# A change to a kernel

A Trainium2 kernel in raw Bass. Each change is traced through the code before it is run; then its result is given, and at the end why.

## The inputs

From the reference program:

~~~python
D_MODEL = 1024
BATCH = 1
SEQ = 512
DEPTH = 2
N_META = 16
D_MIX = D_MODEL
D_CONV = D_MIX // 2
CONV_WIDTH = 31
N_HEADS = 8
HEAD_DIM = 64
D_ATTN = N_HEADS * HEAD_DIM
N_IDX_HEADS = 8
IDX_DIM = 64
TOPK_MAX = 256
ROPE_THETA = 10000.0
Q_BLOCK = 64
POS_BLOCK = 128
LN_EPS = 1e-5
IDX_SCALE = IDX_DIM ** -0.5
IDX_W_SCALE = N_IDX_HEADS ** -0.5
DEEPNORM_ALPHA = (2.0 * DEPTH) ** 0.25
DEEPNORM_BETA = (8.0 * DEPTH) ** -0.25
IN_SIZES = [D_CONV, D_CONV, D_CONV, D_ATTN, D_ATTN, D_ATTN, D_ATTN,
            N_IDX_HEADS * IDX_DIM, IDX_DIM, N_IDX_HEADS]
D_IN = sum(IN_SIZES)
IN_SPLITS = [sum(IN_SIZES[:i + 1]) for i in range(len(IN_SIZES) - 1)]
DEPTH_2 = 1
GRID_W = 64
N_Q_HEADS = 8
N_KV_HEADS = 2
GQA_GROUP = N_Q_HEADS // N_KV_HEADS
ATTN_WIDTH = N_Q_HEADS * HEAD_DIM
KV_WIDTH = N_KV_HEADS * HEAD_DIM
Q_BLOCK_2 = 128
AXIAL_DIM = HEAD_DIM // 2
CHUNK = 128
N_GROUPS = 8
GMLP_WIDTH = 512
GROUP_DIM = GMLP_WIDTH // N_GROUPS
N_BRANCHES = 2
EPS = 1e-6
def setup_inputs(seed=0):
    out = dict(first_inputs(seed))
    for name, value in second_inputs(seed + 1).items():
        if name != "x":
            out[name + "_2"] = value
    return out
def setup_inputs(seed=0):
    import zlib
    import numpy as np
    out = dict(_drawn_inputs(seed))
    spreads = {}
    factors = {'conv_b': 8.0,
     'conv_ln_g': 8.0,
     'conv_ln_b': 8.0,
     'post_ln_g': 3.804,
     'post_ln_b': 3.414,
     'q_gain_2': 22.035,
     'k_gain_2': 8.0,
     'ln_v_gain_2': 23.06,
     'ln_v_bias_2': 57.509,
     'b_spatial_2': 22.08,
     'b_merge_2': 8.0}
    for name, (base, spread) in spreads.items():
        noise = np.random.default_rng([zlib.crc32(name.encode()), seed]).standard_normal(out[name].shape)
        drawn = base * np.exp(spread * noise) if base else spread * noise
        out[name] = __import__('jax').numpy.asarray(drawn.astype(out[name].dtype))
    for name, factor in factors.items():
        out[name] = (out[name] * factor).astype(out[name].dtype)
    return out
~~~

## The kernel

This version passes the check below. Parts that the changes do not touch are left out, as marked.

~~~python
from contextlib import ExitStack
import numpy as np
import concourse.bass as bass
from concourse import mybir
ALU = mybir.AluOpType
ACT = mybir.ActivationFunctionType
F32 = mybir.dt.float32
F32R = mybir.dt.float32r
BF16 = mybir.dt.bfloat16
P = 128
D = 1024
KD = D // P
SEQ = 512
META = 16
L = META + SEQ
# ... lines 16 to 18 left out
CT = DC // P
# ... lines 20 to 22 left out
DEPTH = 2
ALPHA = (2.0 * DEPTH) ** 0.25
LN_EPS = 1e-5
EPS = 1e-6
# ... lines 27 to 36 left out
END = [s + n for s, n in zip(START, SIZE)]
# ... lines 38 to 54 left out
def weight_stream():
# ... lines 56 to 65 left out
    def output(l, tiles):
        for n in range(2):
            for half in range(2):
                blocks.append(((l, "wo", n, half), BLOCK, (l, "wo", n, tiles[-1])))
            uses.extend((l, "wo", n, t) for t in tiles)
    def early_output(l, tiles):
        blocks.append(((l, "wo", 0, 0), BLOCK, (l, "wo", 0, 4, "conv")))
        blocks.append(((l, "wo", 1, 0), BLOCK, (l, "wo", 1, 3, "conv")))
        for n in range(2):
            blocks.append(((l, "wo", n, 1), BLOCK, (l, "wo", n, 4)))
        for n in range(2):
            uses.extend((l, "wo", n, t) for t in tiles if (n, t) < (1, 3) and t < 4)
        uses.extend([(l, "wo", 0, 4, "conv"), (l, "wo", 1, 4, "conv"), (l, "wo", 1, 3, "conv"), (l, "wo", 1, 3),
                     (l, "wo", 0, 4), (l, "wo", 1, 4)])
# ... lines 80 to 90 left out
    for l in range(DEPTH):
# ... lines 92 to 99 left out
        gates(l, "zc")
# ... lines 101 to 104 left out
    halves(l, "q", range(4))
    for name in ("vin", "u", "gb"):
        halves(l, name, range(4))
    pairs(l, "ga")
    for c in range(0, 2 * KD, 2):
        blocks.append(((l, "gm", c), BLOCK, (l, "gm", c + 1)))
        uses.extend([(l, "gm", c), (l, "gm", c + 1)])
    for d in (0, 4):
        for name in ("yb", "ya"):
            blocks.append(((l, name, d), BLOCK, (l, name, d + 3)))
        uses.extend((l, name, d + i) for i in range(4) for name in ("yb", "ya"))
    output(l, range(4))
    return blocks, uses
BLOCKS, USES = weight_stream()
NUMBER = {key: n for n, (key, _, _) in enumerate(BLOCKS)}
SPLIT_AT = {}
for _n in range(RING, len(BLOCKS)):
    _at = USES.index(BLOCKS[_n - RING][2]) + 1
    if USES[_at] in SPLIT_AT and USES[_at][1] != "wo":
        _at += 1
    SPLIT_AT.setdefault(USES[_at], []).append(_n)
V_CONVW = 0
V_CONVB = V_CONVW + DEPTH * TAP_COUNT * CT
V_CLNG = V_CONVB + DEPTH * CT
V_CLNB = V_CLNG + DEPTH * CT
V_BMERGE = V_CLNB + DEPTH * CT
V_BSPAT = V_BMERGE + 2 * KD
V_COUNT = V_BSPAT + GROUPS
def attention_items(l):
    return [(t, hd) for t in query_tiles(l) for hd in range(HEADS)]
BESIDE_INDEX = (("a", 2), ("g", 2), ("a", 3), ("g", 3))
# ... lines 136 to 160 stand in the diff
    TAPS += [(0, 11 + _i), (1, _i)]
TAPS += [(1, tap) for tap in range(TAP_COUNT - 11, TAP_COUNT)]
TAPS += [(2, tap) for tap in range(15)]
for _i in range(TAP_COUNT - 15):
# ... lines 165 to 179 stand in the diff
    first = TAPS_AHEAD
    for i, count in enumerate(TAPS_BY_ITEM):
        todo["dve"][i].append(("taps", first, first + count))
        first += count
    for t, i, forth, back in CONV_AT[l]:
# ... lines 185 to 193 stand in the diff
    for j, t in enumerate(tiles[:-1]):
        i = (j + 1) * HEADS + 1
        todo["dve_middle"][i].append(("y", "attn", t))
        todo["act"][i].append(("hi", "attn", t))
        todo["pool"][i + 1].append(("lo", "attn", t))
    for i, j, key in SPLITS_AT[l]:
        todo["act"][i].append(("split", NUMBER[(l, *key)], 0))
        todo["act"][j].append(("split", NUMBER[(l, *key)], 1))
        todo["pool"][j].append(("weights", NUMBER[(l, *key)]))
    for i, part, t, buf in OUTPUT_AT[l]:
        todo["pe"][i].append(("wo", part, t, buf))
        todo["dve"][i + 1].append(("residual", part, t))
    for t, i in POST_AT[l]:
        todo["dve"][i].append(("aggregate", t))
        todo["pool"][i].append(("deviation", "post", t))
        todo["dve"][i + 1].append(("post", t))
        if l == DEPTH - 1:
            todo["act"][i + 1].append(("square", t))
# ... lines 212 to 218 stand in the diff
Y_SLOT = {"attn": 0, "conv": 1}
SHIFT_USES = [(l, name, c) for l in range(DEPTH)
              for name, c in [("g", 0), ("g", 1)] + [("qi", c) for c in range(CT)] + [("ki", 0), ("g", 2), ("g", 3)]
              + [(name, c) for name in ("q", "k") for c in range(CT)]]
SHIFT_AT = {use: n for n, use in enumerate(SHIFT_USES)}
class Signal:
    def __init__(self, sem, counted):
        self.sem = sem
        self.counted = counted
        self.steps = {}
    def mark(self, step):
        assert step not in self.steps, step
        self.steps[step] = len(self.steps) + 1
        return self.sem
    def at(self, step):
        if self.counted is None:
            return 1
        return self.counted[step]
def build(nc, io, counted):
    with ExitStack() as ctx:
        signals = {}
        known_bufs = counted["psum"] if counted else None
        psum_of = {}
        def signal(name):
            s = Signal(ctx.enter_context(nc.semaphore(name)), counted[name] if counted else None)
            signals[name] = s
            return s
        where = [1152]
        def sb(name, shape, dtype=F32, at=None):
            size = 2 if dtype == BF16 else 4
            n = size
            for s in shape[1:]:
                n *= s
            n = -(-n // 32) * 32
            offset = where[0] if at is None else at
            if at is None:
                where[0] += n
            return nc.alloc_sbuf_tensor_at(name, shape, dtype, offset=offset)
        whi = [sb(f"w_hi{i}", [P, BLOCK], F32R) for i in range(RING)]
        RAW_AT = where[0]
        raw = [sb(f"w_raw{i}", [P, BLOCK]) for i in range(RING)]
        wlo = [sb(f"w_lo{i}", [P, BLOCK], F32R, at=RAW_AT + 4 * BLOCK * i) for i in range(RING)]
        xhi = sb("x_hi", [P, KD, L], F32R)
        xlo = sb("x_lo", [P, KD, L], F32R)
        H_AT = where[0]
        h = sb("h", [P, 5, D])
        ident = sb("ident", [P, P])
        COS_AT = where[0]
        cos = sb("cos", [P, L])
        sin = sb("sin", [P, L])
        vec = sb("vec", [P, V_COUNT])
        bmerge = sb("b_merge_half", [P, 2 * KD])
        widx = sb("w_idx", [P, 4, HEADS])
        stats = sb("stats", [P, 5, 2, 6])
        meanvar = sb("meanvar", [P, 5, 2])
        veps = sb("var_eps", [P, 16])
        rstd = sb("rstd", [P, 16])
        squares = sb("qk_squares", [P, 4, 10])
        unit = sb("qk_unit", [P, 4, 10])
        minus_half = sb("minus_half", [P, 16])
        top8 = sb("top8", [P, 4, 8])
        nmax = sb("neg_max", [P, 4])
        psums = sb("prob_sums", [P, 4])
        rsums = sb("prob_rsums", [P, 4])
        BLOCK2_AT = where[0]
        U_AT = where[0]
        u = sb("u", [P, CT, 560])
        ACC_AT = where[0]
        acc = sb("conv_acc", [P, CT, L])
        ln_g = sb("post_ln_g", [P, D], at=ACC_AT)
        ln_b = sb("post_ln_b", [P, D], at=ACC_AT + 4 * D)
        assert 2 * D <= CT * L
        zc = sb("zc", [P, CT, L])
        QI_AT = where[0]
        qi = sb("q_idx", [P, CT, L])
        za = sb("za", [P, CT, L], at=QI_AT)
        Q_AT = where[0]
        q = sb("q", [P, CT, L])
        relu = [sb(f"relu{i}", [P, L], at=Q_AT + 4 * L * i) for i in range(8)]
        K_AT = where[0]
        k = sb("k", [P, CT, L])
        xt0 = sb("x_first", [P, KD, L], at=Q_AT)
        hn = [sb("h_normed0", [P, D], at=K_AT + 4 * D), sb("h_normed1", [P, D], at=where[0])]
        v = sb("v", [P, 5, DC])
        XS_AT = where[0]
        xs = [sb(f"shifted{i}", [P, L]) for i in range(4)]
        cnorm = [None] + [sb(f"conv_normed{t}", [P, DC], at=XS_AT + 2048 * (t - 1)) for t in MAIN]
        SC_AT = where[0]
        score = sb("score", [P, SCORES])
        pt = [sb("probs_t0", [P, 640], at=SC_AT), sb("probs_t1", [P, 640], at=SC_AT + 2560),
              sb("probs_t2", [P, SEQ], at=U_AT + 128), sb("probs_t3", [P, SEQ], at=U_AT + 4 * 560 + 128)]
        pt_meta = [pt[0][0:META, SEQ:SEQ + P], pt[1][0:META, SEQ:SEQ + P],
                   sb("probs_t2_meta", [P, P], at=U_AT + 8 * 560 + 128)[0:META, :],
                   sb("probs_t3_meta", [P, P], at=U_AT + 8 * 560 + 640)[0:META, :]]
        square = sb("square", [P, D], at=SC_AT)
        KI_AT = where[0]
        ki = sb("k_idx", [P, L])
        mask = sb("mask", [P, SCORES + 16], BF16)
# ... lines 317 to 325 left out
        gain = sb("norm_gain", [P, D], at=SL_AT)
        square_early = sb("square_early", [P, D], BF16, at=TH_AT)
# ... lines 328 to 370 left out
        fgain = sb("final_gain", [P, D], at=H_AT)
        bank = {x: ctx.enter_context(nc.psum_tensor(f"psum_{x}", [P, 2, 512], F32)) for x in "ABCD"}
        def psum(use):
            name, first = known_bufs[use] if known_bufs else ("A", 0)
# ... lines 375 to 389 left out
        dve_took = signal("dve_took")
# ... lines 391 to 393 left out
        exp_made = signal("exp_made")
# ... lines 395 to 413 left out
        pool_step = signal("pool_step")
        set_up = signal("set_up")
        normed = signal("normed")
        TAKEN_BY_DVE = {"za", "zc", "fwd", "S", "wo", "xT", "vmix", "gmT", "ya", "yb", "qkT"}
        def taken(use):
            if use[1] in ("O", "O2"):
                return y_made.sem, y_made.at((use[0], "attn", use[2]))
# ... lines 421 to 423 left out
        extras = {l: attention_extras(l) for l in range(DEPTH)}
# ... lines 425 to 427 left out
        def _(sp):
            def load_weights(n):
                key, width, _ = BLOCKS[n]
# ... lines 431 to 439 left out
            def load_post_ln(l):
                sp.wait_ge(psum_full.sem, psum_full.at((l, "fwd", 4)))
                sp.dma_start(ln_g[:, :], row(io["post_ln_g"][l], D)).then_inc(ln_loaded, 16)
                sp.dma_start(ln_b[:, :], row(io["post_ln_b"][l], D)).then_inc(ln_loaded, 16)
            def load_block2():
                sp.wait_ge(psum_full.sem, psum_full.at((DEPTH - 1, "fwd", 4)))
                for dst, src in (
                    (c2[:, :, :], io["axial_cos"]), (s2[:, :, :], io["axial_sin"]),
                    (qg[:, :], row(io["q_gain_2"][0], HD)), (kg[:, :], row(io["k_gain_2"][0], HD)),
                    (fgain[:, :], row(io["final_gain_2"], D)),
                ):
                    sp.dma_start(dst, src).then_inc(block2_loaded, 16)
                sp.wait_ge(y_made.sem, y_made.at((DEPTH - 1, "conv", 4)))
                sp.dma_start(gain[:, :], row(io["norm_gain_2"][0], D)).then_inc(gain_loaded, 16)
# ... lines 454 to 487 left out
        def _(act):
# ... lines 489 to 510 left out
            def shift_buffer(use):
                n = SHIFT_AT[use]
                if n >= 4:
# ... lines 514 to 516 left out
                    elif before[1] in ("q", "k"):
# ... lines 518 to 521 left out
            def take_channels(l, name, c):
                use = (l, name, c)
                first = META if l and name in ("q", "qi") else 0
                ps, _ = halves(use, first)
# ... lines 526 to 529 left out
                elif name == "g":
                    buf = shift_buffer(use)
                    act.activation(pair(buf[:, :]), ps, ACT.Tanh, scale=0.5).then_inc(act_took.mark(use), 1)
                else:
                    dst = {"qi": qi, "q": q, "k": k}[name]
                    if name == "qi" and l == 1 and c == 0:
                        act.wait_ge(y_made.sem, y_made.at((0, "attn", 4)))
# ... lines 537 to 546 left out
            def take_index_keys(l):
                use = (l, "ki", 0)
                ps, _ = halves(use, 0)
# ... lines 550 to 576 left out
            def gate_tanh(l, name, c, half):
                use = (l, name, c, half)
                a, b = column_halves(META if l else 0)[half]
                if l == 1 and name == "zc":
                    act.wait_ge(y_made.sem, y_made.at((0, "conv", 4)))
                act.activation({"za": za, "zc": zc}[name][:, c, a:b], full(use)[:, 0, 0:b - a], ACT.Tanh, scale=0.5) \
# ... lines 583 to 591 left out
            def exps(l, i):
                t, hd = items[l][i]
                n = SIZE[t]
                act.wait_ge(dve_took.sem, dve_took.at((l, "S", t, hd)))
                act.activation(e[i % 4][0:n, 0:END[t]], e[i % 4][0:n, 0:END[t]], ACT.Exp, scale=-1.0,
                               bias=nmax[0:n, i % 4:i % 4 + 1],
                               accum_out=psums[0:n, i % 4:i % 4 + 1]).then_inc(exp_made.mark((l, i)), 1)
            def take_probs_t(l, i):
# ... lines 600 to 604 left out
                if t == 0:
                    act.activation(dst[0:META, 0:n], bank["A"][0:META, 0, 0:n], ACT.Copy).then_inc(act_took.mark(use), 1)
                elif t < 4:
                    act.activation(dst[:, 0:t * P + n], bank["A"][:, 0, 0:t * P + n], ACT.Copy) \
                        .then_inc(act_took.mark(use), 1)
                else:
                    act.activation(dst[:, 0:t * P], bank["A"][:, 0, 0:t * P], ACT.Copy)
                    act.activation(pt_meta[i % 4][:, 0:n], bank["B"][0:META, 1, 0:n], ACT.Copy) \
                        .then_inc(act_took.mark(use), 1)
            def y_hi(l, part, t):
                c = 0 if part == "conv" else CT
                j = Y_SLOT[part]
                act.wait_ge(y_made.sem, y_made.at((l, part, t)))
                act.activation(xhi[:, c:c + CT, START[t]:END[t]], yt[j][:, :, 0:SIZE[t]], ACT.Copy) \
                    .then_inc(hi_made.mark((l, part, t)), 1)
            def pair_meta(step, pair_, ks, n):
                act.activation(pair_[:, ks, 0:n], xhi[:, ks, 0:n], ACT.Copy)
                act.activation(pair_[:, ks, 32:32 + n], xlo[:, ks, 0:n], ACT.Copy) \
                    .then_inc(meta_paired.mark(step), 1)
            def conv_affine(l, t):
                use = (l, "back", t)
                ps = full(use)
                if t - 2 in query_tiles(l):
                    act.wait_ge(y_made.sem, y_made.at((l, "conv", t - 2)))
                n = SIZE[t]
                for c in range(CT):
                    at = l * CT + c
                    got = act.activation(sl[t % 2][:, c, 0:n], ps[:, 0, c * P:c * P + n], ACT.Identity,
                                         scale=vec[:, V_CLNG + at:V_CLNG + at + 1], bias=vec[:, V_CLNB + at:V_CLNB + at + 1])
                got.then_inc(act_took.mark(use), 1)
                act.wait_ge(act_took.sem, act_took.at(use))
                act.activation(th[t % 2][:, :, 0:n], sl[t % 2][:, :, 0:n], ACT.Tanh, scale=0.5) \
                    .then_inc(exp_made.mark((l, "tanh", t)), 1)
            def x_hi(l, t):
                use = (l, "xT", t)
                ps = full(use)
                n = SIZE[t]
                act.activation(xhi[:, :, START[t]:END[t]],
                               ps[:, :, :].rearrange("p a (k n) -> p (a k) n", n=P)[:, :, 0:n], ACT.Copy) \
                    .then_inc(hi_made.mark((l, "x", t)), 1)
            def squares(t, dst):
                l = DEPTH - 1
                act.wait_ge(normed.sem, normed.at((l, "h", t)))
                if t > 1:
                    act.wait_ge(exp_made.sem, exp_made.at((2, "in", t - 1)))
                act.activation(dst[:, :], h[:, t, :], ACT.Square, accum_out=psums[:, t - 1:t]) \
                    .then_inc(exp_made.mark((2, "in", t)), 1)
            for c in range(4):
                act.wait_ge(xt0_loaded[c], 16)
                act.activation(xhi[:, 2 * c:2 * c + 2, :], xt0[:, 2 * c:2 * c + 2, :], ACT.Copy) \
                    .then_inc(hi_made.mark((0, "x0", c)), 1)
                if c == 0:
                    act.wait_ge(raw_loaded[0], 16)
                    for half in range(2):
                        a, b = half * BLOCK // 2, (half + 1) * BLOCK // 2
                        act.activation(whi[0][:, a:b], raw[0][:, a:b], ACT.Copy) \
                            .then_inc(hi_made.mark((0, "w0", half)), 1)
            split_hi(1)
            act.wait_ge(consts_loaded, 64)
            act.activation(bmerge[:, :], vec[:, V_BMERGE:V_BSPAT], ACT.Copy, scale=0.5) \
                .then_inc(small_made.mark("bmerge"), 1)
            act.wait_ge(small_made.sem, small_made.at("bmerge"))
            for l in range(DEPTH):
                if l == 0:
                    for name in ("a", "g"):
                        for c in (0, 1):
                            take_channels(l, name, c)
                            if name == "a":
                                split_hi(2 + c)
                else:
                    for c in (0, 1):
                        for name in ("a", "g"):
                            take_channels(l, name, c)
                for c in range(CT):
                    take_channels(l, "qi", c)
                take_index_keys(l)
                for i, (name, c) in enumerate(BESIDE_INDEX):
                    take_channels(l, name, c)
                    if i == 0:
                        index_weights(l)
# ... lines 685 to 693 left out
                for gate in GATES_AHEAD[:2]:
                    gate_tanh(l, *gate)
                split_hi(NUMBER[(l, "zc", 0)])
                for gate in GATES_AHEAD[2:]:
                    gate_tanh(l, *gate)
                todo = extras[l]["act"]
                n = len(items[l])
                def woven(i):
                    for op in todo[i]:
                        if op[0] in ("za", "zc"):
                            gate_tanh(l, *op)
                        elif op[0] == "affine":
                            conv_affine(l, op[1])
                        elif op[0] == "split":
                            split_hi(*op[1:])
                        elif op[0] == "square":
                            squares(op[1], square_early)
                        elif op[0] == "meta":
# ... lines 712 to 714 left out
                            pair_meta((l, part), meta_pair[1], slice(0, CT) if part == "conv" else slice(CT, KD), META)
# ... lines 716 to 727 left out
                y_hi(l, "attn", 4)
                next_blocks((l, "wo", 1, 4, "conv"))
                if l < DEPTH - 1:
                    x_hi(l, 0)
                    x_hi(l, 1)
                    next_blocks((l, "wo", 1, 3))
                    for t in (2, 3, 4):
                        x_hi(l, t)
                    next_blocks((l, "wo", 1, 4))
                else:
# ... lines 738 to 740 left out
                    next_blocks((l, "wo", 1, 3))
                    x_hi(l, 3)
                    squares(4, square)
                    next_blocks((l, "wo", 1, 4))
                    x_hi(l, 4)
            def take_rows(name, t):
# ... lines 747 to 751 left out
                elif name == "kv":
                    act.activation(qrow[t][:, 8:10, :], ps[:, 0, 0:P].rearrange("p (h d) -> p h d", d=HD), ACT.Copy)
                    act.activation(v2[:, t, :], ps[:, 0, P:2 * P], ACT.Copy).then_inc(act_took.mark(use), 1)
                elif name == "vin":
                    act.activation(vv[:, t, :], ps[:, 0, :], ACT.Gelu_apprx_tanh).then_inc(act_took.mark(use), 1)
                elif name == "u":
# ... lines 758 to 785 left out
            def exps2(i):
# ... lines 787 to 789 left out
                act.activation(e2[i % 3][:, :], psum(use)[:, 0, :], ACT.Exp, bias=nmax[:, i % 4:i % 4 + 1],
                               accum_out=psums[:, i % 4:i % 4 + 1]).then_inc(act_took.mark(use), 1)
# ... lines 792 to 798 left out
            def part_hi(part, t):
# ... lines 800 to 804 left out
                else:
                    act.wait_ge(y_made.sem, y_made.at((2, "attn", t)))
                    act.activation(attn_hi[:, :, c0:c1], yt2[t % 2][:, :].rearrange("p (c n) -> p c n", n=P), ACT.Copy) \
                        .then_inc(hi_made.mark((2, "attn", t)), 1)
# ... lines 809 to 825 left out
            for i in range(0, n, 2):
# ... lines 827 to 831 left out
                if i and i % HEADS == 0:
                    part_hi("attn", i // HEADS - 1)
# ... lines 834 to 840 left out
            part_hi("attn", 3)
# ... lines 842 to 848 left out
            next_blocks((2, "wo", 0, 0))
            for t in range(4):
                act.wait_ge(dve_took.sem, dve_took.at((2, "wo", 1, t)))
                act.activation(tg[:, 2 * t:2 * t + 2, :], h[:, t + 1, :].rearrange("p (a b) -> p a b", a=2), ACT.Square,
                               accum_out=psums[:, t:t + 1]).then_inc(exp_made.mark(("out", t)), 1)
        @block.gpsimd
        def _(pool):
            def split_lo(n):
                width = BLOCKS[n][1]
                pool.wait_ge(weights_minus.sem, weights_minus.at(n))
                pool.dma_start(wlo[n % RING][:, 0:width], io["weights"][n, :, 0:width], accum_op=ALU.add) \
                    .then_inc(weights_lo[n % RING], 16)
            def next_blocks(use):
                for n in SPLIT_AT.get(use, []):
                    split_lo(n)
            def reciprocal_deviation(step, src, n, rows, slot, scale, eps):
                pool.tensor_scalar(veps[0:rows, slot:slot + n], src, scale, eps, ALU.mult, ALU.add) \
                    .then_inc(pool_step.mark(step), 1)
                pool.wait_ge(pool_step.sem, pool_step.at(step))
                pool.tensor_tensor(rstd[0:rows, slot:slot + n], veps[0:rows, slot:slot + n],
                                   minus_half[0:rows, 0:n], ALU.pow).then_inc(rstd_made.mark(step), 1)
            def part_low(l, part, t):
                n = SIZE[t]
                c = 0 if part == "conv" else CT
                pool.wait_ge(hi_made.sem, hi_made.at((l, part, t)))
                pool.tensor_tensor(xlo[:, c:c + CT, START[t]:END[t]], yt[Y_SLOT[part]][:, :, 0:n],
                                   xhi[:, c:c + CT, START[t]:END[t]].bitcast(F32), ALU.subtract) \
                    .then_inc(part_lo.mark((l, part, t)), 1)
            def rope(use):
                l, name, c = use
                first = META if l and name == "q" else 0
                buf = xs[SHIFT_AT[use] % 4][:, first:L]
                turned = {"q": q, "k": k}[name][:, c, first:L]
                pool.wait_ge(act_took.sem, act_took.at(use))
                pool.tensor_tensor(buf, buf, sin[:, first:L], ALU.mult).then_inc(pool_step.mark((use, "sin")), 1)
                pool.tensor_tensor(turned, turned, cos[:, first:L], ALU.mult).then_inc(pool_step.mark((use, "cos")), 1)
                pool.wait_ge(pool_step.sem, pool_step.at((use, "cos")))
                pool.tensor_tensor(turned, turned, buf, ALU.add).then_inc(pool_rope.mark(use), 1)
            def ln_deviation(step, t, rows):
                pool.wait_ge(stats_made.sem, stats_made.at(step))
                reciprocal_deviation(step, meanvar[0:rows, t, 1:2], 1, rows, t, 1.0, LN_EPS)
            def input_deviation(t):
                pool.wait_ge(exp_made.sem, exp_made.at((2, "in", t)))
                reciprocal_deviation((2, "in", t), psums[:, t - 1:t], 1, P, 8 + t, 1.0 / D, EPS)
            pool.memset(u[:, :, 0:PAD], 0.0).then_inc(set_up.mark("pad"), 1)
            pool.memset(minus_half[:, :], -0.5).then_inc(set_up.mark("half"), 1)
            pool.memset(mask[0:META, MASK0_AT:MASK0_AT + META], 0.0).then_inc(set_up.mark("mask"), 1)
            pool.wait_ge(set_up.sem, set_up.at("mask"))
            pool.affine_select(out=mask[0:META, MASK0_AT:MASK0_AT + META],
                               in_=mask[0:META, MASK0_AT:MASK0_AT + META], compare_op=ALU.is_ge, fill=HIDE,
                               base=0, pattern=[[-1, META]], channel_multiplier=1) \
                .then_inc(set_up.mark("mask0"), 1)
            for n in range(BY_DVE, RING):
                split_lo(n)
            pool.wait_ge(consts_loaded, 64)
            for l in range(DEPTH):
                for use in USES[USES.index((l, "a", 0)):USES.index((l, "q", 0))]:
                    next_blocks(use)
                for t in INDEX_ORDER:
                    a = SCORE_AT[t] + START[t]
                    pool.wait_ge(score_added.sem, score_added.at((l, HEADS - 1, t)))
                    pool.affine_select(out=score[:, a:a + P], in_=score[:, a:a + P], compare_op=ALU.is_ge,
                                       fill=FILL, base=0, pattern=[[-1, P]], channel_multiplier=1) \
                        .then_inc(causal_done.mark((l, "score", t)), 1)
                for use in USES[USES.index((l, "q", 0)):USES.index((l, "za", 0, 0))]:
                    if use[1] in ("q", "k"):
                        rope(use)
                    next_blocks(use)
                pool.wait_ge(act_took.sem, act_took.at((l, "v", 0)))
                pool.tensor_tensor(v[0:META, 0, :], v[0:META, 0, :], e[3][0:META, 0:DC], ALU.add) \
                    .then_inc(pool_step.mark((l, "v", 0)), 1)
                for t in MAIN:
                    a = SCORE_AT[t] + START[t]
                    pool.wait_ge(mask_made.sem, mask_made.at((l, t)))
                    pool.affine_select(out=mask[:, a:a + P], in_=mask[:, a:a + P], compare_op=ALU.is_ge,
                                       fill=HIDE, base=0, pattern=[[-1, P]], channel_multiplier=1) \
                        .then_inc(causal_done.mark((l, "mask", t)), 1)
                split_lo(NUMBER[(l, "zc", 0)])
                for ops in extras[l]["pool"]:
                    for op in ops:
                        if op[0] == "deviation":
                            ln_deviation((l, *op[1:]), op[2], SIZE[op[2]])
                        elif op[0] == "weights":
                            split_lo(op[1])
                        elif op[0] == "clear":
                            pool.wait_ge(psum_full.sem, psum_full.at((l, "back", 0)))
                            pool.memset(meta_pair[1][:, :, :].bitcast(F32), 0.0).then_inc(set_up.mark("meta"), 1)
                        elif op[0] == "input":
# ... lines 937 to 939 left out
                part_low(l, "attn", 4)
                next_blocks((l, "wo", 1, 4, "conv"))
# ... lines 942 to 944 left out
                next_blocks((l, "wo", 1, 3))
# ... lines 946 to 948 left out
                next_blocks((l, "wo", 1, 4))
            def unit_scale(name, t):
# ... lines 951 to 953 left out
                pool.tensor_scalar(squares[:, t, h0:h1], squares[:, t, h0:h1], 1.0 / HD, EPS, ALU.mult, ALU.add) \
# ... lines 955 to 966 left out
            for t in range(4):
                pool.wait_ge(stats_made.sem, stats_made.at((2, "v", t)))
                reciprocal_deviation((2, "v", t), meanvar[:, t, 1:2], 1, P, 12 + t, 1.0, EPS)
# ... lines 970 to 977 left out
            next_blocks((2, "wo", 0, 0))
            for t in range(4):
                pool.wait_ge(exp_made.sem, exp_made.at(("out", t)))
                reciprocal_deviation(("out", t), psums[:, t:t + 1], 1, P, t, 1.0 / D, EPS)
        @block.tensor
        def _(pe):
# ... lines 984 to 997 left out
            def weights(n):
                if 0 < n < BY_DVE:
                    pe.wait_ge(first_lo.sem, first_lo.at(n))
                elif n:
# ... lines 1002 to 1018 left out
            def pieces_of(l, name):
                (a, m), (_, b) = column_halves(META if l and name in ("zc", "za", "q", "qi") else 0)
# ... lines 1021 to 1027 left out
            def gate_half(l, name, c, half, buf):
                use = (l, name, c, half)
                w, cols, at = channel_weights(l, name, c)
                _, a, b = pieces_of(l, name)[half]
# ... lines 1032 to 1069 left out
            def logits(uses, banks, qs, ks_of, hd, t):
# ... lines 1071 to 1075 left out
                for i, (a, b) in enumerate(pieces):
# ... lines 1077 to 1082 left out
            def index_scores(l, hd):
                pe.wait_ge(rope_made.sem, rope_made.at((l, "ki", "copy")))
                pe.wait_ge(rope_made.sem, rope_made.at((l, "qi", hd // 2)))
                for t in INDEX_ORDER:
                    uses = [(l, "idx", hd + odd, t) for odd in range(2)]
                    if t == 4:
                        banks = [claim(use, "CD"[odd]) for odd, use in enumerate(uses)]
                    else:
                        buf = {3: index_buf[0], 2: "C", 1: "D"}[t]
                        banks = [claim(use, buf, (odd,)) for odd, use in enumerate(uses)]
                    logits(uses, banks, qi, ki, hd, t)
            def attention_logits(l, i):
# ... lines 1095 to 1099 left out
                banks = [claim(use, "CD"[odd], (0,) if t < 4 else (0, 1)) for odd, use in enumerate(uses)]
                logits(uses, banks, q, k[:, hd // 2, :], hd, t)
            def turn_probs(l, i):
# ... lines 1103 to 1105 left out
                main = claim(use, "A", (0,))
                if t == 4:
                    claim(use, "B", (1,))
# ... lines 1109 to 1114 left out
                else:
                    meta = bank["B"][0:META, 1, 0:n]
                pe.transpose(meta, src[0:n, 0:META], ident[0:n, 0:n]).then_inc(psum_full.mark(use), 1)
            def probs_times_v(l, i):
# ... lines 1119 to 1121 left out
                ps = claim(use, "B", (0,)) if hd == 0 else bank["B"]
# ... lines 1123 to 1163 left out
            def output_half(l, n, half, t, ps):
                part = ("conv", "attn")[half]
                pe.wait_ge(part_lo.sem, part_lo.at((l, part, t)))
                w = [block_[:, :].rearrange("p (k c) -> p k c", k=4) for block_ in weights(NUMBER[(l, "wo", n, half)])]
# ... lines 1168 to 1178 left out
            def output_rows(l, n, t, buf, bank_=1):
                use = (l, "wo", n, t)
                ps = claim(use, buf, (bank_,))[:, 0, :]
                mm = output_half(l, n, 0, t, ps)
                if (n, t) == (1, 3):
                    mm.then_inc(psum_full.mark((l, "wo", 1, 3, "conv")), 1)
                output_half(l, n, 1, t, ps).then_inc(psum_full.mark(use), 1)
            def output_conv(l, n):
                ps = claim((l, "wo", n, 4), OUTPUT_BANK[n], (1,))[:, 0, :]
                output_half(l, n, 0, 4, ps).then_inc(psum_full.mark((l, "wo", n, 4, "conv")), 1)
            def output_attn(l, n):
                output_half(l, n, 1, 4, bank[OUTPUT_BANK[n]][:, 1, :]).then_inc(psum_full.mark((l, "wo", n, 4)), 1)
            def x_ready(l, t):
                pe.wait_ge(dve_took.sem, dve_took.at((l, "xT", t)))
            for l in range(DEPTH):
                if l == 0:
                    uses = [(0, "a", c) for c in (0, 1)]
                    banks = [claim(use, next_buf("AB")) for use in uses]
                    w, cols, _ = channel_weights(0, "a", 0)
# ... lines 1198 to 1243 left out
                for i, (name, c) in enumerate(BESIDE_INDEX):
# ... lines 1245 to 1254 left out
                todo = extras[l]["pe"]
                n = len(items[l])
                for gate, buf in zip(GATES_AHEAD, GATE_BANKS_AHEAD):
                    gate_half(l, *gate, buf)
                def woven(i):
                    for op in todo[i]:
                        if op[0] in ("za", "zc"):
                            gate_half(l, *op, "AB"[op[1] % 2])
                        elif op[0] == "fwd":
                            turn_conv(l, *op[1:])
                        elif op[0] == "back":
                            turn_conv_back(l, *op[1:])
                        elif op[0] == "wo":
# ... lines 1268 to 1287 left out
                output_rows(l, 1, 3, "A", 0)
# ... lines 1289 to 1294 left out
            SPARE = "B", (1,)
# ... lines 1296 to 1334 left out
            def turn_probs2(i):
                t, hd = items2[i]
                use = (2, "PT2", t, hd)
                ps = claim(use, "A", (i % 2,))
# ... lines 1339 to 1342 left out
            def probs_times_v2(i):
                t, hd = items2[i]
                ps = claim((2, "O2", t), "B", (0,)) if hd == 0 else bank["B"]
# ... lines 1346 to 1397 left out
            for d in range(KD):
                branch("yb", d, None if d else "C")
                if d == 0:
                    for t in range(4):
                        pe.wait_ge(lo_made.sem, lo_made.at((2, "attn", t)))
                branch("ya", d)
            for half in range(2):
                for t in range(4):
                    def merged(kt):
                        pe.wait_ge(lo_made.sem, lo_made.at((2, "y", kt)))
                    rows((2, "wo", half, t), NUMBER[(2, "wo", half, 0)], x, P * t, 2,
                         waits=merged if half + t == 0 else None)
        @block.vector
        def _(dve):
# ... lines 1412 to 1421 left out
            def conv(l, first, last):
# ... lines 1423 to 1489 left out
            def conv_stats(l, t):
                ps = full((l, "fwd", t))
                n = SIZE[t]
                step = (l, "conv", t)
# ... lines 1494 to 1496 left out
            def conv_norm(l, t):
                use = (l, "fwd", t)
                n = SIZE[t]
                dve.wait_ge(stats_made.sem, stats_made.at((l, "conv", t)))
                dve.wait_ge(rstd_made.sem, rstd_made.at((l, "conv", t)))
                dve.tensor_scalar(cnorm[t][0:n, :], psum(use)[0:n, 0, :], meanvar[0:n, t, 0:1], rstd[0:n, t:t + 1],
                                  ALU.subtract, ALU.mult).then_inc(dve_took.mark(use), 1)
            def masked_logits(l, i):
# ... lines 1505 to 1512 left out
                elif i == 3:
# ... lines 1514 to 1523 left out
            def normalise(l, i):
# ... lines 1525 to 1527 left out
                dve.reciprocal(rsums[0:n, i % 4:i % 4 + 1], psums[0:n, i % 4:i % 4 + 1]).then_inc(rsum_made.mark((l, i)), 1)
# ... lines 1529 to 1532 left out
            def gate(l, name, c, half):
                use = (l, name, c, half)
                a, b = column_halves(META if l else 0)[half]
                dst = {"za": za, "zc": zc}[name][:, c, a:b]
# ... lines 1537 to 1539 left out
            def y_part(l, part, t):
# ... lines 1541 to 1546 left out
                if part == "attn":
                    use = (l, "O", t)
                    ps = full(use)
                    _, middle = column_halves(META if l else 0)[0]
                    dve.wait_ge(dve_took.sem, dve_took.at((l, "za", CT - 1, 0 if END[t] <= middle else 1)))
# ... lines 1552 to 1554 left out
                else:
# ... lines 1556 to 1560 left out
                    _, middle = column_halves(META if l else 0)[0]
                    dve.wait_ge(dve_took.sem, dve_took.at((l, "zc", CT - 1, 0 if END[t] <= middle else 1)))
                    dve.scalar_tensor_tensor(dst, z, 0.25, zc[:, :, START[t]:END[t]], ALU.mult, ALU.mult) \
                        .then_inc(y_made.mark((l, part, t)), 1)
            def residual(l, half, t):
                use = (l, "wo", half, t)
# ... lines 1567 to 1610 left out
                dve.tensor_tensor(xlo[:, :, START[t]:END[t]], src, xhi[:, :, START[t]:END[t]].bitcast(F32),
                                  ALU.subtract).then_inc(dve_took.mark(use), 1)
            for c in range(4):
                dve.wait_ge(hi_made.sem, hi_made.at((0, "x0", c)))
                dve.tensor_tensor(xlo[:, 2 * c:2 * c + 2, :], xt0[:, 2 * c:2 * c + 2, :],
                                  xhi[:, 2 * c:2 * c + 2, :].bitcast(F32), ALU.subtract) \
                    .then_inc(lo_made.mark((0, "x0", c)), 1)
                if c < 2:
                    a, b = c * BLOCK // 2, (c + 1) * BLOCK // 2
                    dve.wait_ge(hi_made.sem, hi_made.at((0, "w0", c)))
                    dve.tensor_tensor(wlo[0][:, a:b], raw[0][:, a:b], whi[0][:, a:b].bitcast(F32), ALU.subtract) \
                        .then_inc(lo_made.mark((0, "w0", c)), 1)
            for n in range(1, BY_DVE):
                dve.wait_ge(hi_made.sem, hi_made.at(("w", n)))
                dve.tensor_tensor(wlo[n][:, :], raw[n][:, :], whi[n][:, :].bitcast(F32), ALU.subtract) \
                    .then_inc(first_lo.mark(n), 1)
            dve.wait_ge(consts_loaded, 64)
            dve.wait_ge(set_up.sem, set_up.at("mask0"))
            for l in range(DEPTH):
                gate_conv_input(l, 0)
                conv(l, 0, 11)
                gate_conv_input(l, 1)
                conv(l, 11, 19)
                for c, last in enumerate((24, 29, 34, 37)):
                    rope(l, "qi", c)
                    conv(l, (19, 24, 29, 34)[c], last)
                rope(l, "ki", 0)
                for i, last in enumerate((44, 51, 57, 62)):
                    conv(l, (37, 44, 51, 57)[i], last)
                    add_scores(l, 2 * i)
                    if i == 1:
                        gate_conv_input(l, 2)
# ... lines 1643 to 1649 stand in the diff
                        if op[0] in ("za", "zc"):
                            gate(l, *op)
                        elif op[0] == "taps":
# ... lines 1653 to 1660 stand in the diff
                            aggregate(l, op[1])
                        elif op[0] == "post":
                            post_norm(l, op[1])
                        else:
                            y_part(l, *op[1:])
                for op in GATES_AHEAD[:2]:
                    gate(l, *op)
                masked_logits(l, 0)
                masked_logits(l, 1)
                normalise(l, 0)
                normalise(l, 1)
                for i in range(0, n, 2):
# ... lines 1673 to 1678 stand in the diff
                        y_part(l, *op[1:])
                    woven(i)
                    woven(i + 1)
                y_part(l, "attn", 4)
                if l < DEPTH - 1:
                    residual(l, 1, 3)
                    aggregate(l, 3)
                    x_lo(l, 0)
                    x_lo(l, 1)
                    post_norm(l, 3)
                    residual(l, 0, 4)
                    x_lo(l, 2)
                    residual(l, 1, 4)
                    aggregate(l, 4)
                    post_norm(l, 4)
                    x_lo(l, 3)
                else:
                    second_input(1)
                    second_input(2)
                    x_lo(l, 1)
                    residual(l, 1, 3)
                    aggregate(l, 3)
                    post_norm(l, 3)
                    residual(l, 0, 4)
                    x_lo(l, 2)
                    second_input(3)
                    residual(l, 1, 4)
                    aggregate(l, 4)
                    post_norm(l, 4)
                    x_lo(l, 3)
                    second_input(4)
# ... lines 1710 to 1813 left out
            def normalise2(i):
                t, hd = items2[i]
                dve.wait_ge(act_took.sem, act_took.at((2, "S2", t, hd)))
                dve.reciprocal(rsums[:, i % 4:i % 4 + 1], psums[:, i % 4:i % 4 + 1]).then_inc(rsum_made.mark((2, i)), 1)
# ... lines 1818 to 1820 left out
            def attn2_part(t):
                use = (2, "O2", t)
                dve.wait_ge(psum_full.sem, psum_full.at((2, "PV2", t, HEADS - 1)))
                if t >= 2:
                    dve.wait_ge(lo_made.sem, lo_made.at((2, "attn", t - 2)))
                dve.tensor_tensor(yt2[t % 2][:, :].rearrange("p (c n) -> p c n", n=P),
                                  psum(use)[:, 0, :].rearrange("p (c n) -> p c n", n=P),
                                  sga[:, :, P * t:P * t + P], ALU.mult).then_inc(y_made.mark((2, "attn", t)), 1)
            def attn2_lo(t):
                dve.wait_ge(hi_made.sem, hi_made.at((2, "attn", t)))
                c0, c1 = P * t, P * t + P
                dve.tensor_tensor(attn_lo[:, :, c0:c1], yt2[t % 2][:, :].rearrange("p (c n) -> p c n", n=P),
                                  attn_hi[:, :, c0:c1].bitcast(F32), ALU.subtract).then_inc(lo_made.mark((2, "attn", t)), 1)
# ... lines 1834 to 1846 left out
            def last_residual(half, t):
                use = (2, "wo", half, t)
# ... lines 1849 to 1925 left out
def pack_weights(i):
    sizes = [512, 512, 512, 512, 512, 512, 512, 512, 64, 8]
    names = ["a", "g", "zc", "q", "k", "v", "za", "qi", "ki", "wi"]
    at = dict(zip(names, np.cumsum([0] + sizes)))
    names2 = ["q", "kv", "ga", "u", "vin", "gb", "gm"]
    at2 = dict(zip(names2, np.cumsum([0, 512, 256, 512, 512, 512, 512])))
    out = np.empty((len(BLOCKS), P, BLOCK), np.asarray(i["w_in"]).dtype)
    for n, (key, _, _) in enumerate(BLOCKS):
        l, name, x = key[0], key[1], key[2]
        if l < DEPTH:
            w = i["w_in"][l]
            if name == "wo":
                out[n] = half_block(i["w_out"][l], key[3], 512 * x)
            elif name == "v":
                out[n] = half_block(w, x, at["v"])
            elif name == "ki":
# ... lines 1942 to 1944 left out
        else:
            w = i["w_in_2"][0]
            if name == "wo":
                out[n] = half_block(i["w_out_2"][0], key[3], 512 * x)
            elif name in ("ya", "yb"):
                out[n] = half_block(i["w_proj_attn_2" if name == "ya" else "w_proj_gmlp_2"][0], 0, P * x)
            elif name in ("q", "vin", "u", "gb"):
# ... lines 1952 to 1962 left out
def kernel(**inputs):
# ... lines 1964 to 1980 left out
    def program(counted):
# ... lines 1982 to 1984 left out
        io["out"] = nc.dram_tensor("out_0", (1, SEQ, D), F32, kind="ExternalOutput").ap()
        return nc, build(nc, io, counted)
    _, counted = program(None)
# ... lines 1988 to 1991 left out
~~~

## The check

Each version is built for the chip and then run in the instruction-level simulator with its race detector on. The run must end, and the outputs must be finite and agree with the reference within bounds. A version can fail by a data race, a semaphore race, a deadlock, NaN or inf, wrong values, a read of memory that it has not written, or a refusal by the build. The simulator fills memory that was never written with NaN and refuses most reads of bytes that still belong to an earlier tile. The race detector takes semaphore waits and drains, with what follows from them, as order. Queue order serves between TensorE's matmuls and transposes, except in the row-tile case below; on another engine it does not order a compute instruction's write after an earlier compute instruction's read, whatever the distance. It also counts as data races, when nothing orders them, two engines on one PSUM bank and 32-partition quadrant, reads included; two matmuls from different row tiles of one tiling mode into one bank and quadrant; and two Pool instructions in which different Q7 cores both read or both write the same 16 partitions, the cores being counted from each operand's start partition. A wait on an engine's compute instruction covers its earlier compute instructions. Most reads of SBUF or PSUM bytes last written under another tensor's name are refused, padding included.

## Change 1, to the kernel above

~~~diff
--- before.py
+++ after.py
@@ -136,25 +136,26 @@
 INDEX_ORDER = (4, 3, 2, 1)
 GATES_AHEAD = (("za", 0, 0), ("za", 1, 0), ("za", 0, 1), ("za", 1, 1))
 GATE_BANKS_AHEAD = ("A", "B", "C", "D")
+GATE_ITEMS = (0, 1, 2, 3, 4, 4, 5, 6, 6, 7, 8, 9)
 GATES_AT = (("za", 2, 0), ("za", 3, 0), ("za", 2, 1), ("za", 3, 1),
             ("zc", 0, 0), ("zc", 1, 0), ("zc", 0, 1), ("zc", 1, 1),
             ("zc", 2, 0), ("zc", 3, 0), ("zc", 2, 1), ("zc", 3, 1))
 CONV_AT = {
-    0: ((0, 12, "D", "C"), (1, 14, "B", "C"), (2, 16, "D", "C"), (3, 18, "B", "C"), (4, 20, "D", "C")),
-    1: ((1, 12, "D", "C"), (2, 14, "B", "C"), (3, 16, "D", "C"), (4, 18, "B", "C")),
+    0: ((0, 10, "D", "C"), (1, 12, "B", "C"), (2, 14, "D", "C"), (3, 16, "B", "C"), (4, 18, "D", "C")),
+    1: ((1, 10, "D", "C"), (2, 12, "B", "C"), (3, 14, "D", "C"), (4, 16, "B", "C")),
 }
 OUTPUT_AT = {
-    0: ((19, 0, 0, "A"), (21, 0, 1, "B"), (24, 1, 0, "A"), (25, 1, 1, "B"), (27, 0, 2, "A"), (30, 1, 2, "A"),
+    0: ((17, 0, 0, "A"), (19, 0, 1, "B"), (23, 1, 0, "A"), (24, 1, 1, "B"), (27, 0, 2, "A"), (29, 1, 2, "A"),
         (35, 0, 3, "A")),
-    1: ((19, 0, 1, "A"), (21, 0, 2, "B"), (23, 1, 1, "A"), (25, 1, 2, "A"), (29, 0, 3, "A")),
+    1: ((17, 0, 1, "A"), (19, 0, 2, "B"), (21, 1, 1, "A"), (23, 1, 2, "A"), (27, 0, 3, "A")),
 }
-META_AT = ((18, "attn"), (19, "conv"))
-POST_AT = {0: ((0, 26), (1, 30), (2, 34)), 1: ((1, 26), (2, 28))}
+META_AT = ((16, "attn"), (16, "conv"))
+POST_AT = {0: ((0, 26), (1, 28), (2, 34)), 1: ((1, 22), (2, 26))}
 OUTPUT_CONV_AT = {0: 39, 1: 31}
 OUTPUT_BANK = ("A", "B")
 SPLITS_AT = {
-    0: ((0, 1, ("zc", 2)), (2, 3, ("wo", 0, 0)), (6, 7, ("wo", 1, 0)), (10, 11, ("wo", 0, 1)), (19, 21, ("wo", 1, 1))),
-    1: ((0, 1, ("zc", 2)), (2, 3, ("wo", 0, 0)), (6, 7, ("wo", 1, 0)), (10, 11, ("wo", 0, 1)), (16, 18, ("wo", 1, 1))),
+    0: ((0, 1, ("zc", 2)), (2, 3, ("wo", 0, 0)), (5, 6, ("wo", 1, 0)), (8, 9, ("wo", 0, 1)), (19, 19, ("wo", 1, 1))),
+    1: ((0, 1, ("zc", 2)), (2, 3, ("wo", 0, 0)), (5, 6, ("wo", 1, 0)), (8, 9, ("wo", 0, 1)), (17, 17, ("wo", 1, 1))),
 }
 TAPS = [(0, tap) for tap in range(11)]
 for _i in range(TAP_COUNT - 11):
@@ -165,15 +166,15 @@
     TAPS += [(2, 15 + _i), (3, _i)]
 TAPS += [(3, tap) for tap in range(TAP_COUNT - 15, TAP_COUNT)]
 TAPS_AHEAD = 86
-TAPS_BY_ITEM = (3, 3, 3, 3, 3, 3, 3, 3, 4, 4, 3, 3)
+TAPS_BY_ITEM = (4, 3, 4, 3, 5, 4, 5, 4, 3, 3)
 assert TAPS_AHEAD + sum(TAPS_BY_ITEM) == len(TAPS)
 def attention_extras(l):
     tiles = list(query_tiles(l))
     n = len(attention_items(l))
-    todo = {engine: [[] for _ in range(n)] for engine in ("pe", "act", "dve_middle", "dve", "pool")}
+    todo = {engine: [[] for _ in range(n)] for engine in ("pe", "act", "dve_early", "dve_middle", "dve", "pool")}
     for gate in GATES_AHEAD[2:]:
         todo["dve"][0].append(gate)
-    for i, gate in enumerate(GATES_AT):
+    for i, gate in zip(GATE_ITEMS, GATES_AT):
         todo["pe"][i].append(gate)
         todo["act"][i].append(gate)
         todo["dve"][i + 1].append(gate)
@@ -185,9 +186,9 @@
         todo["pe"][i].append(("fwd", t, forth))
         todo["dve"][i + 1].append(("stats", t))
         todo["pool"][i + 1].append(("deviation", "conv", t))
-        todo["dve"][i + 2].append(("norm", t))
+        todo["dve_early"][i + 2].append(("norm", t))
         todo["pe"][i + 3].append(("back", t, back))
-        todo["act"][i + 3].append(("affine", t))
+        todo["act"][i + 4].append(("affine", t))
         todo["dve"][i + 5].append(("y", "conv", t))
         todo["act"][i + 5].append(("hi", "conv", t))
         todo["pool"][i + 5].append(("lo", "conv", t))
@@ -212,7 +213,7 @@
             todo["pool"][i + 1].append(("input", t))
     todo["pe"][OUTPUT_CONV_AT[l]].append(("wo conv", 0))
     if l == 0:
-        todo["pool"][17].append(("clear", 0))
+        todo["pool"][14].append(("clear", 0))
         for i, part in META_AT:
             todo["act"][i].append(("meta", part))
     return todo
@@ -1643,7 +1644,7 @@
                 gate_conv_input(l, 3)
                 topk(l)
                 conv(l, 62, TAPS_AHEAD)
-                middle, todo = extras[l]["dve_middle"], extras[l]["dve"]
+                early, middle, todo = extras[l]["dve_early"], extras[l]["dve_middle"], extras[l]["dve"]
                 n = len(items[l])
                 def woven(i):
                     for op in todo[i]:
@@ -1653,8 +1654,6 @@
                             conv(l, *op[1:])
                         elif op[0] == "stats":
                             conv_stats(l, op[1])
-                        elif op[0] == "norm":
-                            conv_norm(l, op[1])
                         elif op[0] == "residual":
                             residual(l, *op[1:])
                         elif op[0] == "aggregate":
@@ -1673,6 +1672,8 @@
                     if i + 2 < n:
                         masked_logits(l, i + 2)
                         masked_logits(l, i + 3)
+                        for op in early[i]:
+                            conv_norm(l, op[1])
                         normalise(l, i + 2)
                         normalise(l, i + 3)
                     for op in middle[i] + middle[i + 1]:
~~~

### Trace

1. The diff, hunk by hunk.
 - `GATE_ITEMS` is new: the 12 gates go to items 0,1,2,3,4,4,5,6,6,7,8,9 (PSUM A/B).
 - `CONV_AT` moves two items earlier (PSUM D/B/C).
 - `OUTPUT_AT` moves by 0 to 2 items.
 - `META_AT` becomes 16 and 16. `POST_AT` becomes (0,26),(1,28),(2,34) for layer 0 and (1,22),(2,26) for layer 1, touching `meanvar`, `rstd`, `psums`.
 - `SPLITS_AT` changes for weight ring slots.
 - `TAPS_BY_ITEM` has ten entries. The norms get a list `dve_early`, and the affine goes to ACT `i + 4`.
 - The clear of `meta_pair[1]` goes from pool 17 to 14.
 - The vector loop runs `early[i]` between `masked_logits` and `normalise`.

2. Taps. 4+3+4+3+5+4+5+4+3+3 = 38, and the old tuple also sums to 38, so the assert holds. The last taps are in vector `woven(9)`, and the first `fwd` is on PE at item 10. The order taps, then transpose, is kept.

3. Does `early[i]`, read only for even i, lose a norm? The norms sit at `i + 2` = 12, 14, 16, 18, 20 in layer 0 and 12 to 18 in layer 1. All are even and satisfy `i + 2 < n` (n = 40 and 32). Stats for the first tile are in `woven(11)`, run in pair 10, before `early[12]`. `conv_norm` waits `stats_made` and `rstd_made`. No norm is lost.

4. Conv chain for one tile, first entry: fwd 10, stats 11, norm 12, back 13, affine 14, y 15. Affine waits for `back` at PE 13, and y at DVE 15 follows the tanh at ACT 14. For t=2 in layer 0, affine at 18 waits `y_made` of t=0, which is at 15. The next back at PE 15 takes C after the affine at ACT 14, in the same pair. The PE and ACT pair loops are partly left out, so their inner order cannot be checked; no printed line shows a cycle.

5. Gates. Buffer A is used at items 0,2,4,5,6,8. The claim at 5 needs the DVE gate of item 4, in `woven(5)`; the claim at 6 needs `woven(6)`. DVE `woven(5)` handles the two item-4 gates, both issued by PE at item 4. DVE `woven(7)` handles two item-6 gates, both issued at PE item 6. The hidden loop lines again decide the inner order; nothing printed closes a cycle.

6. Splits and outputs. `("wo",1,1)` is split at ACT 19 (layer 0) and 17 (layer 1), and n=1 rows start at PE 23 and 21. `("wo",0,1)` is split at 8/9, before PE 17. Output t=1 of layer 0 at 19 needs attn lo at pool 18 and conv lo at pool 17. Layer 1, t=3 at 27 needs attn lo at pool 26. `output_half` waits `part_lo`. These close.

7. Meta. The clear at pool 14 waits `psum_full` of `back` 0, produced at PE 13, and the hi and lo of conv tile 0 come at 15. The pairing at ACT 16 is after both. The waits of the meta op are left out, as is the buffer's address.

8. Post norm. Layer 1, t=1: PE rows n=0 at 17 and n=1 at 21, residual at DVE 22, and aggregate at DVE 22, appended after it. Then post at DVE 23, square at ACT 23, input deviation at pool 23. Layer 1, t=2: n=1 at PE 23, residual 24, aggregate 26. The data dependences hold.

9. Which columns of `psums` does the square touch? `squares` writes `accum_out=psums[:, t - 1:t]`, so t=1 writes column 0. `input_deviation` on Pool reads `psums[:, t - 1:t]`, again column 0. `exps` writes `psums[0:n, i % 4:i % 4 + 1]`. Items with i % 4 = 0 near here are 24 and 28.

10. Before the square: exps(24) belongs to pair 22, and `normalise(24)` reads column 0 on DVE in pair 22. The square waits `normed.at((l, "h", 1))`, set by the post norm in DVE `woven(23)`, after that reciprocal. This side is ordered.

11. After the square: formerly aggregate t=1 stood at 26, so the square was at ACT 27. The vector loop takes logits 28 and 29 in pair 26, before `woven(27)`, and n = 32. So exps(28) was the last softmax writer of column 0 and came before the square. Now the square is at 23, and exps(28) comes after it, writing column 0 again. Does anything make exps(28) wait for Pool's read at pool 23?

12. `exps` waits only `dve_took.at((l, "S", t, hd))`. That DVE step is `masked_logits(28)` in pair 26, before `woven(26)`. Earlier DVE waits on Pool include `rstd_made` for post t=1 (pool 22, before the `("input", 1)` op of pool 23) and the conv deviations, up to 17. The next Pool results DVE needs are post t=2's deviation at pool 26, consumed at DVE 27, after `masked_logits(28)`.

13. Through PE: logits 28 come before `woven(27)`. The `part_lo` values PE has needed by then are conv up to tile 4 (pool 21) and attn tile 2 (pool 18); attn tile 3's low part is pool 26, needed at PE 27. The last weights op of the attention is pool 17. Through ACT: `y_hi` of attn 3 at ACT 25 waits `y_made` from DVE `middle[25]`. That y can only reuse `yt[0]` after attn tile 2's low part, pool 18. `squares(2)` comes at ACT 27 and waits `exp_made`, ACT's own semaphore. No path found carries the signal of the `tensor_scalar` at pool 23.

14. So Pool's read of `psums[:, 0]` for `(2, "in", 1)` and ACT's accumulator write of exps(28) on the same bytes are unordered. The Trainium overview page states that engines are independent processors which synchronize only through semaphores, and that unsynced access to the same memory is a hazard. The items between them are distance, not order. For t=2, column 1 is squared at ACT 27, after exps(29) in pair 26, so it does not recur.

15. Weighing: norms, taps, splits and output order close. The pair-order question in steps 4 and 5 stays open because of hidden lines, with no fault shown. The `psums` column 0 conflict follows from printed lines on every schedule, and the detector would report it even if Pool's read is early enough in time to give right values. The forecast is a data race between Pool's input deviation for tile 1 and the later softmax sum of item 28 in layer 1.

Verdict before the run: it fails with a data race (chance of passing: 10 in 100).

### Result

The version failed with a data race.

~~~text
RaceCondition: Single-core race (core 0)
WRITE(prob_sums_79) without proper synchronization with prior op READ(prob_sums_79) which is Pool instruction #163, but this WRITE is only synchronized with Pool instructions through #162.
Prior Instruction I-2220 :  PL TensorScalarPtr wait:S[exp_made]>=108 out=[dt.float32@var_eps_72_set+9:[[16, 128], [1, 1]]] in=[dt.float32@prob_sums_79_set:[[4, 128], [1, 1]], 0.0009765625, 0.000001] op0=AluOpType.mult reverse0=False op1=AluOpType.add reverse1=False apply_transpose=False is_tensor_scalar_addr=False is_scalar_tensor_tensor=False is_tensor_tensor_scan=False negate_second_output=False  update:S[pool_step]++1
Current Instruction I-1429 : ACT Activation wait:S[dve_took]>=129 out=[dt.float32@exps0_121_set:[[528, 128], [1, 528]], dt.float32@prob_sums_79_set:[[4, 128], [1, 1]]] in=[dt.float32@exps0_121_set:[[528, 128], [1, 528]], dt.float32@neg_max_78_set:[[4, 128], [1, 1]], -1, 0] func=ActivationFunctionType.Exp  update:S[exp_made]++1
~~~

## Trying a fix

Steps 11 to 14 found it. The message's prior operation, I-2220, is the Pool `tensor_scalar` of `(2, "in", 1)`, #163. The current one, I-1429, is an `exps` in tile 4, item 28, ordered only through #162. The squares need columns that no softmax item writes.

~~~diff
--- before.py
+++ after.py
@@ -280,5 +280,5 @@
         top8 = sb("top8", [P, 4, 8])
         nmax = sb("neg_max", [P, 4])
-        psums = sb("prob_sums", [P, 4])
+        psums = sb("prob_sums", [P, 8])
         rsums = sb("prob_rsums", [P, 4])
         BLOCK2_AT = where[0]
@@ -649,5 +649,5 @@
                 if t > 1:
                     act.wait_ge(exp_made.sem, exp_made.at((2, "in", t - 1)))
-                act.activation(dst[:, :], h[:, t, :], ACT.Square, accum_out=psums[:, t - 1:t]) \
+                act.activation(dst[:, :], h[:, t, :], ACT.Square, accum_out=psums[:, t + 3:t + 4]) \
                     .then_inc(exp_made.mark((2, "in", t)), 1)
             for c in range(4):
@@ -891,5 +891,5 @@
             def input_deviation(t):
                 pool.wait_ge(exp_made.sem, exp_made.at((2, "in", t)))
-                reciprocal_deviation((2, "in", t), psums[:, t - 1:t], 1, P, 8 + t, 1.0 / D, EPS)
+                reciprocal_deviation((2, "in", t), psums[:, t + 3:t + 4], 1, P, 8 + t, 1.0 / D, EPS)
             pool.memset(u[:, :, 0:PAD], 0.0).then_inc(set_up.mark("pad"), 1)
             pool.memset(minus_half[:, :], -0.5).then_inc(set_up.mark("half"), 1)
~~~

Tiles 1 to 4 use columns 4 to 7, while `exps`, `exps2` and the last squares keep 0 to 3, so the two accesses share no bytes. Four floats were already padded from 16 to 32 bytes, which eight fill exactly, so no address moves. No count changes. The risks are a left-out line that reads the old columns, or a later race in layer 1 that this one hid; both look small. Chance of passing: 87 in 100.

The patched version passed the check.

The run confirms that separate columns remove the race and that no second fault was hidden behind it; the patched version was not run on a chip. It cures the fault: no semaphore is added, and nothing of the change is given up. Four more floats per partition fill bytes that were already padding. The forecast's worry about left-out readers of the old columns did not come true. No other place needs mending.

## Why change 1 failed

The rule comes from the check: a write on one engine must be ordered, by semaphore waits or drains and what follows from them, after an earlier read of the same bytes on another. Before the change, the square of tile 1 stood at item 27, after the sum of item 28 in pair 26, the last softmax write of column 0 in layer 1.

A chip is exposed too: by the Trainium overview page, a late Pool read could take a softmax sum as tile 1's sum of squares. Whether timing ever allows that is not known.

The trace in hindsight. Steps 9 to 14 decided it. One detail of step 13 is false: before the logits of item 28, PE has issued output rows only for tiles 1 and 2 of layer 1, so it has needed the conv low parts only up to tile 2 (pool 17). Tile 3's is needed at PE 27 and tile 4's at PE 31. All of these come before pool 23, so the conclusion of the step stands. Step 15 goes too far in saying that the conflict follows from printed lines on every schedule: the ACT pair loop and parts of `masked_logits` and `normalise` are left out, and it is the message that shows the missing order. Steps 4 and 5 left the pair order open, step 7 the meta waits, and steps 10, 11 and 13 relied in part on unprinted loop lines. The patched version keeps the whole new schedule and passes, so those doubts close for the simulator.

To carry over. When a schedule table moves one user of a small shared scratch column earlier, list every later writer of that column and find what orders it after the last earlier read on another engine, be it a semaphore wait, a drain or a chain of them. Check slots indexed by tile against slots indexed by item modulo 4.
